# Transformer encoder layer: two SwiGLU feed-forwards, grouped attention, gated embedding projection

A Trainium2 kernel in Tile, and a series of changes to it. Each change is traced through the code, then its result is given.

Every product with a weight matrix goes through `product`: `load_pairs` loads weight rows in pieces of up to four 128-row blocks into `raw`, then the Scalar and Vector engines split them into `wh` and `wl` pairs of two blocks. Three matmuls per row block and token tile accumulate `xh*wh`, `xl*wh` and `xh*wl` into the two `acc` PSUM tiles, one for each 128-token tile. Some transposes, norm factors and other side work are queued in `later` and issued after a product's step, and `mid` issues the first token tile's epilogue during the last step of the second. The layer runs a first feed-forward, four groups of four attention heads, an output projection whose first two column blocks start on twelve of the sixteen row blocks, a second feed-forward, and a gated projection. Tile derives the semaphores from tile accesses and hands out each tag's slots in the order of first writes.

## The inputs

The reference program's inputs, by name, type and shape:

~~~text
x: float32 [1, 256, 2048]
p: float32 [1, 1, 256, 256]
ffn1_pre_g: float32 [1, 2048]
ffn1_w_gate: float32 [1, 2048, 5632]
ffn1_w_up: float32 [1, 2048, 5632]
ffn1_w_down: float32 [1, 5632, 2048]
ffn1_post_g: float32 [1, 2048]
mix_pre_g: float32 [1, 2048]
w_qkv: float32 [1, 2048, 6144]
na_rpb: float32 [1, 4, 15, 31]
out_g: float32 [1, 2048]
w_o: float32 [1, 2048, 2048]
mix_post_g: float32 [1, 2048]
ffn2_pre_g: float32 [1, 2048]
ffn2_w_gate: float32 [1, 2048, 5632]
ffn2_w_up: float32 [1, 2048, 5632]
ffn2_w_down: float32 [1, 5632, 2048]
ffn2_post_g: float32 [1, 2048]
ple_pre_g: float32 [1, 2048]
w_ple_gate: float32 [1, 2048, 2048]
w_ple_proj: float32 [1, 256, 2048]
ple_post_g: float32 [1, 2048]
~~~

## The kernel

This version passes the check below.

~~~python
from contextlib import ExitStack
import concourse.bass as bass
import concourse.tile as tile
from concourse import mybir
from concourse.masks import make_identity
from concourse._compat import with_exitstack
F32 = mybir.dt.float32
F32R = mybir.dt.float32r
AF = mybir.ActivationFunctionType
ALU = mybir.AluOpType
AX = mybir.AxisListType
PSUM = bass.MemoryType.PSUM
P = 128
D = 2048
S = 256
NT = S // P
DFF = 5632
PLE = 256
HD = 128
GW = 64
NB = 512
KB = NB // P
EPS = 1e-6
FF_GROUPS = (4, 4, 3)
SUPER = 8
MID = 3
BIG = 3.0e38
@with_exitstack
def encoder_layer(ctx: ExitStack, tc: tile.TileContext, a: dict, out: bass.AP):
    nc = tc.nc
    const = ctx.enter_context(tc.tile_pool(name="const", bufs=1))
    resid = ctx.enter_context(tc.tile_pool(name="resid", bufs=1))
    acts = ctx.enter_context(tc.tile_pool(name="acts", bufs=1))
    wpool = ctx.enter_context(tc.tile_pool(name="wpool", bufs=3))
    gpool = ctx.enter_context(tc.tile_pool(name="gpool", bufs=3))
    work = ctx.enter_context(tc.tile_pool(name="work", bufs=2))
    small = ctx.enter_context(tc.tile_pool(name="small", bufs=4))
    ps_acc = ctx.enter_context(tc.tile_pool(name="ps_acc", bufs=4, space=PSUM))
    ps_tr = ctx.enter_context(tc.tile_pool(name="ps_tr", bufs=2, space=PSUM))
    ps_o = ctx.enter_context(tc.tile_pool(name="ps_o", bufs=2, space=PSUM))
    ident = const.tile([P, P], F32, name="ident")
    make_identity(nc, ident)
    mhalf = const.tile([P, 8], F32, name="mhalf")
    nc.gpsimd.memset(mhalf, -0.5)
    def load_pairs(w, r0, nk, c0, g, piece=4):
        pairs = []
        for k0 in range(0, nk, piece):
            n = min(piece, nk - k0)
            raw = wpool.tile([P, 4, NB], F32, name="raw", bufs=3)
            rows_ = w[r0 + k0 * P : r0 + (k0 + n) * P, c0 : c0 + NB]
            raw_loads.append(nc.sync.dma_start(raw[:, :n], rows_.rearrange("(k p) n -> p k n", p=P)))
            for j in range(0, n, 2):
                wh = wpool.tile([P, 2, NB], F32R, name="wh", bufs=6)
                wl = wpool.tile([P, 2, NB], F32R, name="wl", bufs=6)
                if g is None:
                    nc.scalar.copy(wh, raw[:, j : j + 2])
                    nc.vector.tensor_tensor(wl, raw[:, j : j + 2], wh.bitcast(F32), op=ALU.subtract)
                else:
                    for i in range(2):
                        k = r0 // P + k0 + j + i
                        nc.scalar.activation(wh[:, i], raw[:, j + i], AF.Copy, scale=g[:, k : k + 1])
                        nc.vector.scalar_tensor_tensor(
                            wl[:, i], raw[:, j + i], g[:, k : k + 1], wh[:, i].bitcast(F32),
                            op0=ALU.mult, op1=ALU.subtract,
                        )
                pairs.append((wh, wl))
        return pairs
    later, raw_loads = [], []
    def product(acc, lhs, w, r0, c0, g=None, first=True, last=True, step=SUPER, ahead=None, mid=None, jobs=True):
        nk = len(lhs)
        s0 = 0
        while s0 < nk:
            n = (nk - s0) % step or step
            if ahead is not None:
                ahead()
            pairs = load_pairs(w, r0 + s0 * P, n, c0, g)
            for t in range(NT):
                tok = slice(t * P, (t + 1) * P)
                for k in range(n):
                    if mid is not None and t == NT - 1 and s0 + n == nk and k == n - MID:
                        mid()
                    wh, wl = pairs[k // 2]
                    xh, xl = lhs[s0 + k]
                    lead = first and s0 + k == 0
                    tail = last and s0 + k == nk - 1
                    nc.tensor.matmul(acc[t], xh[:, tok], wh[:, k % 2], start=lead, stop=False)
                    nc.tensor.matmul(acc[t], xl[:, tok], wh[:, k % 2], start=False, stop=False)
                    nc.tensor.matmul(acc[t], xh[:, tok], wl[:, k % 2], start=False, stop=tail)
            s0 += n
            if jobs:
                for job in later:
                    job()
                later.clear()
    def accs(name):
        return [ps_acc.tile([P, NB], F32, name=f"{name}{t}", tag="acc") for t in range(NT)]
    def gain(g, c0, name):
        t = gpool.tile([P, NB], F32, name=name, tag="gain")
        nc.sync.dma_start(t, bass.AP(tensor=g.tensor, offset=g.offset + c0, ap=[[0, P], [1, NB]]))
        return t
    def rsqrt_mean(v, n, scale):
        m = small.tile([P, 1], F32, name="m")
        r = small.tile([P, 1], F32, name="r", bufs=16)
        c = scale * scale
        nc.vector.tensor_reduce(m, v, axis=AX.X, op=ALU.add)
        nc.vector.tensor_scalar(m, m, c / n, c * EPS, op0=ALU.mult, op1=ALU.add)
        nc.gpsimd.tensor_tensor(r, m, mhalf[:, :1], op=ALU.pow)
        return r
    def squares(x, acc_col):
        sq = work.tile([P, NB], F32, name="sq", tag="sq")
        nc.scalar.activation(sq, x, AF.Square, accum_out=acc_col)
    def transposed_split(x, hi, lo, t):
        tr = ps_tr.tile([P, KB, P], F32, name="tr", tag="tr")
        for k in range(KB):
            nc.tensor.transpose(tr[:, k], x[:, k * P : (k + 1) * P], ident)
        tok = slice(t * P, (t + 1) * P)
        nc.scalar.copy(hi[:, :, tok], tr)
        nc.vector.tensor_tensor(lo[:, :, tok], tr, hi[:, :, tok].bitcast(F32), op=ALU.subtract)
    def new_split(pool, name, bufs):
        hi = pool.tile([P, KB, S], F32R, name=f"{name}_h", tag=f"{name}_h", bufs=bufs)
        lo = pool.tile([P, KB, S], F32R, name=f"{name}_l", tag=f"{name}_l", bufs=bufs)
        return hi, lo
    def rows(blocks):
        return [(hi[:, k], lo[:, k]) for hi, lo in blocks for k in range(KB)]
    h = resid.tile([P, NT, D], F32, name="h")
    row_g = const.tile([P, 5, D // P], F32, name="row_g")
    nc.sync.dma_start(row_g, a["row_gT"].rearrange("p (i k) -> p i k", i=5))
    xT = a["xT"].rearrange("(k p) s -> p k s", p=P)
    x_blocks = [new_split(acts, "u", D // NB) for _ in range(D // NB)]
    x_load = iter(range(0, D // P, 2))
    def load_x():
        k = next(x_load)
        hi, lo = (u[:, k % KB : k % KB + 2] for u in x_blocks[k // KB])
        xb = work.tile([P, 2, S], F32, name="xb", tag="hg")
        nc.sync.dma_start(xb, xT[:, k : k + 2])
        nc.scalar.copy(hi, xb)
        nc.vector.tensor_tensor(lo, xb, hi.bitcast(F32), op=ALU.subtract)
    h_load = iter(range(NT))
    def load_h():
        t = next(h_load)
        with tc.issue_after(raw_loads[-1].ins):
            nc.sync.dma_start(h[:, t], a["x"][t * P : (t + 1) * P])
    def prenorm_factor(t):
        ss = small.tile([P, D // NB], F32, name="ssh")
        for b in range(D // NB):
            squares(h[:, t, b * NB : (b + 1) * NB], ss[:, b : b + 1])
        return rsqrt_mean(ss, D, 1.0)
    def residual(fg, ssf, scale, blocks, rs):
        blocks += [new_split(acts, "u", D // NB) for _ in range(D // NB)]
        r = []
        for b0 in range(0, D // NB, 2):
            for t in range(NT):
                if b0 == 0:
                    r.append(rsqrt_mean(ssf[t], D, scale))
                for b in range(b0, b0 + 2):
                    cols = slice(b * NB, (b + 1) * NB)
                    nc.vector.scalar_tensor_tensor(
                        h[:, t, cols], fg[:, t, cols], r[t], h[:, t, cols], op0=ALU.mult, op1=ALU.add
                    )
                    transposed_split(h[:, t, cols], *blocks[b], t)
                yield
        later.append(lambda: rs.extend(prenorm_factor(t) for t in range(NT)))
    def square_sums():
        return [small.tile([P, D // NB], F32, name="ssf") for _ in range(NT)]
    def swiglu(pool, f, ssf, res, blocks, rs, g_pre, w_gate, w_up, w_down, g_post):
        lhs = rows(blocks)
        f0 = 0
        for gi, ng in enumerate(FF_GROUPS):
            hid = []
            for nb in range(f0, f0 + ng):
                gate, up = accs("gate"), accs("up")
                gs = []
                def gate_out():
                    for t in range(NT):
                        s = pool.tile([P, NB], F32, name="sig")
                        nc.scalar.activation(s, gate[t], AF.Sigmoid, scale=rs[t])
                        y = pool.tile([P, NB], F32, name="gs", bufs=3)
                        nc.vector.scalar_tensor_tensor(
                            y, gate[t], rs[t], s, op0=ALU.mult, op1=ALU.mult
                        )
                        gs.append(y)
                if rs is None:
                    product(gate, lhs, w_gate, 0, nb * NB, g=g_pre, step=2, ahead=load_x)
                    product(up, lhs, w_up, 0, nb * NB, g=g_pre, ahead=load_h)
                    rs = [prenorm_factor(t) for t in range(NT)]
                    gate_out()
                else:
                    product(gate, lhs, w_gate, 0, nb * NB, g=g_pre)
                    gate_out()
                    product(up, lhs, w_up, 0, nb * NB, g=g_pre)
                split = new_split(pool, "hid", 4)
                for t in range(NT):
                    y = pool.tile([P, NB], F32, name="hm")
                    nc.vector.scalar_tensor_tensor(y, up[t], rs[t], gs[t], op0=ALU.mult, op1=ALU.mult)
                    later.append(lambda y=y, split=split, t=t: transposed_split(y, *split, t))
                hid.append(split)
            last = gi == len(FF_GROUPS) - 1
            hrows = rows(hid)
            for b in range(D // NB):
                gp = gain(g_post, b * NB, "g_post") if last else None
                acc = accs("down")
                def down_out(t):
                    f_t = f[:, t, b * NB : (b + 1) * NB]
                    if gi == 0:
                        nc.scalar.copy(f_t, acc[t])
                    else:
                        nc.vector.tensor_tensor(f_t, f_t, acc[t], op=ALU.add)
                    if last:
                        squares(f_t, ssf[t][:, b : b + 1])
                        nc.vector.tensor_tensor(f_t, f_t, gp, op=ALU.mult)
                def mid():
                    down_out(0)
                    if last and b == D // NB - 1:
                        next(res)
                product(acc, hrows, w_down, f0 * NB, b * NB, mid=mid)
                down_out(1)
            f0 += ng
    with tc.tile_pool(name="ffn1", bufs=2) as pool:
        f = pool.tile([P, NT, D], F32, name="f", bufs=1)
        ssf, u_blocks, u_rs = square_sums(), [], []
        res = residual(f, ssf, 2.0, u_blocks, u_rs)
        swiglu(
            pool, f, ssf, res, x_blocks, None, row_g[:, 0],
            a["ffn1_w_gate"], a["ffn1_w_up"], a["ffn1_w_down"], a["ffn1_post_g"],
        )
        list(res)
    rs = u_rs
    mix = ctx.enter_context(ExitStack())
    pool = mix.enter_context(tc.tile_pool(name="mix", bufs=1))
    with ExitStack() as att:
        mconst = att.enter_context(tc.tile_pool(name="mconst", bufs=1))
        attn = att.enter_context(tc.tile_pool(name="attn", bufs=1))
        dil_bias = mconst.tile([P, NT, S], F32, name="dil_bias")
        nc.sync.dma_start(dil_bias, a["dil_bias"].rearrange("(t p) k -> p t k", p=P))
        na_mask = attn.tile([P, NT, S], F32, name="na_mask", tag="y", bufs=2)
        nc.sync.dma_start(na_mask, a["na_mask"].rearrange("(t p) k -> p t k", p=P))
        na_bias = mconst.tile([P, NT, 4, S], F32, name="na_bias")
        flip = mconst.tile([P, P], F32, name="flip")
        nc.sync.dma_start(flip, a["flip"])
        rpb = a["rpb_pad"]
        n_h, n_dr, n_dc = rpb.shape
        for t in range(NT):
            for h0 in range(0, n_h, 2):
                raw = attn.tile([P, 2, S], F32, name="na_raw", tag="pr", bufs=2)
                for j in range(2):
                    for i in range(2):
                        r = 2 * t + i
                        src = bass.AP(
                            tensor=rpb.tensor,
                            offset=rpb.offset + ((h0 + j) * n_dr + 7 - r) * n_dc,
                            ap=[[1, GW], [n_dc, S // GW], [1, GW]],
                        )
                        nc.sync.dma_start(
                            raw[i * GW : (i + 1) * GW, j].rearrange("p (a c) -> p a c", c=GW), src
                        )
                tr = ps_tr.tile([P, 2, S], F32, name="tr", tag="tr")
                nc.tensor.matmul(tr, flip, raw, start=True, stop=True)
                for j in range(2):
                    nc.vector.tensor_tensor(na_bias[:, t, h0 + j], tr[:, j], na_mask[:, t], op=ALU.add)
        rope = mconst.tile([P, NT, 2, HD], F32, name="rope")
        nc.sync.dma_start(rope, a["rope"].rearrange("(t p) c d -> p t c d", p=P))
        lhs = rows(u_blocks)
        rq = []
        def query_factor():
            for t in range(NT):
                r = small.tile([P, 1], F32, name="rq", bufs=2)
                nc.vector.tensor_scalar(r, rs[t], HD**-0.5, 0.0, op0=ALU.mult, op1=ALU.add)
                rq.append(r)
        later.append(query_factor)
        def heads_transposed(acc, fac, rotate, name):
            xT_ = attn.tile([P, KB, S], F32, name=name)
            def turn(y, t):
                tr = ps_tr.tile([P, KB, P], F32, name="tr", tag="tr")
                for k in range(KB):
                    nc.tensor.transpose(tr[:, k], y[:, k].rearrange("p a d -> p (a d)"), ident)
                nc.scalar.copy(xT_[:, :, t * P : (t + 1) * P], tr)
            for t in range(NT):
                y = attn.tile([P, KB, 2, HD // 2], F32, name="y", tag="y", bufs=2)
                src = acc[t].rearrange("p (h a d) -> p h a d", a=2, d=HD // 2)
                if rotate:
                    z = work.tile([P, KB, 2, HD // 2], F32, name="z", tag="sq")
                    cos = rope[:, t, 0].unsqueeze(1).broadcast_to([P, KB, HD])
                    nsin = rope[:, t, 1, : HD // 2].unsqueeze(1).broadcast_to([P, KB, HD // 2])
                    sin = rope[:, t, 1, HD // 2 :].unsqueeze(1).broadcast_to([P, KB, HD // 2])
                    nc.vector.scalar_tensor_tensor(
                        y.rearrange("p h a d -> p h (a d)"), acc[t].rearrange("p (h d) -> p h d", d=HD),
                        fac[t], cos, op0=ALU.mult, op1=ALU.mult,
                    )
                    nc.vector.scalar_tensor_tensor(
                        z[:, :, 0], src[:, :, 1], fac[t], nsin, op0=ALU.mult, op1=ALU.mult
                    )
                    nc.vector.scalar_tensor_tensor(
                        z[:, :, 1], src[:, :, 0], fac[t], sin, op0=ALU.mult, op1=ALU.mult
                    )
                    nc.vector.tensor_tensor(y, y, z, op=ALU.add)
                else:
                    nc.scalar.activation(y, src, AF.Copy, scale=fac[t])
                later.append(lambda y=y, t=t: turn(y, t))
            return xT_
        def attend(qT, kT, v, bias, o_split):
            for t in range(NT):
                tok = slice(t * P, (t + 1) * P)
                o = ps_o.tile([P, KB, HD], F32, name="o")
                den = small.tile([P, KB], F32, name="den")
                for h0 in range(0, KB, 2):
                    sc = ps_tr.tile([P, 2, S], F32, name="sc", tag="tr")
                    pr = attn.tile([P, 2, S], F32, name="pr", bufs=2)
                    for j in range(2):
                        hh = h0 + j
                        nc.tensor.matmul(sc[:, j], qT[:, hh, tok], kT[:, hh], start=True, stop=True)
                    for j in range(2):
                        hh = h0 + j
                        sb = attn.tile([P, S], F32, name="sb", bufs=2)
                        nmax = small.tile([P, 1], F32, name="nmax")
                        nc.vector.tensor_tensor_reduce(
                            sb, sc[:, j], bias(t, hh), -1.0, BIG,
                            op0=ALU.add, op1=ALU.min, accum_out=nmax,
                        )
                        nc.scalar.activation(
                            pr[:, j], sb, AF.Exp, bias=nmax, scale=-1.0, accum_out=den[:, hh : hh + 1]
                        )
                    pt = ps_tr.tile([P, 2, NT, P], F32, name="pt", tag="tr")
                    for j in range(2):
                        for kt in range(NT):
                            nc.tensor.transpose(pt[:, j, kt], pr[:, j, kt * P : (kt + 1) * P], ident)
                    pts = attn.tile([P, 2, NT, P], F32, name="pts", bufs=2)
                    nc.scalar.copy(pts, pt)
                    for j in range(2):
                        hh = h0 + j
                        for kt in range(NT):
                            nc.tensor.matmul(
                                o[:, hh], pts[:, j, kt], v[:, kt, hh * HD : (hh + 1) * HD],
                                start=kt == 0, stop=kt == NT - 1,
                            )
                sq = work.tile([P, KB, HD], F32, name="sq", tag="sq")
                nc.scalar.activation(sq, o, AF.Square)
                ss = small.tile([P, KB], F32, name="sso")
                nc.vector.tensor_reduce(ss, sq, axis=AX.X, op=ALU.add)
                d2 = small.tile([P, KB], F32, name="d2")
                nc.vector.scalar_tensor_tensor(d2, den, HD * EPS, den, op0=ALU.mult, op1=ALU.mult)
                nc.vector.tensor_tensor(ss, ss, d2, op=ALU.add)
                nc.vector.tensor_scalar(ss, ss, 1.0 / HD, 0.0, op0=ALU.mult, op1=ALU.add)
                ro = small.tile([P, KB], F32, name="ro")
                nc.gpsimd.tensor_tensor(ro, ss, mhalf[:, :KB], op=ALU.pow)
                on = work.tile([P, KB, HD], F32, name="on", tag="hg")
                nc.vector.tensor_tensor(
                    on, o, ro.unsqueeze(2).broadcast_to([P, KB, HD]), op=ALU.mult
                )
                on = on.rearrange("p h d -> p (h d)")
                later.append(lambda on=on, t=t: transposed_split(on, *o_split, t))
        w_na, w_dil = 4 * HD, 12 * HD
        o_blocks = []
        for g in range(4):
            if g == 0:
                c = (0, w_na, 2 * w_na)
            else:
                c = tuple(3 * w_na + i * w_dil + (g - 1) * NB for i in range(3))
            acc = accs("q")
            product(acc, lhs, a["w_qkv"], 0, c[0], g=row_g[:, 1])
            qT = heads_transposed(acc, rq, g > 0, "qT")
            acc = accs("k")
            product(acc, lhs, a["w_qkv"], 0, c[1], g=row_g[:, 1])
            kT = heads_transposed(acc, rs, g > 0, "kT")
            acc = accs("v")
            product(acc, lhs, a["w_qkv"], 0, c[2], g=row_g[:, 1])
            v = attn.tile([P, NT, NB], F32, name="v")
            for t in range(NT):
                nc.scalar.activation(v[:, t], acc[t], AF.Copy, scale=rs[t])
            o_split = new_split(pool, "hid", 4)
            if g == 0:
                bias = lambda t, hh: na_bias[:, t, hh]
            else:
                bias = lambda t, hh: dil_bias[:, t]
            attend(qT, kT, v, bias, o_split)
            o_blocks.append(o_split)
    lhs = rows(o_blocks)
    pool2 = mix.enter_context(tc.tile_pool(name="mix_f", bufs=1))
    f = pool2.tile([P, NT, D], F32, name="f")
    ssf, u_blocks, rs = square_sums(), [], []
    res = residual(f, ssf, 1.0, u_blocks, rs)
    early = 12
    def mix_out(b, acc, t, gp):
        squares(acc[t], ssf[t][:, b : b + 1])
        nc.vector.tensor_tensor(f[:, t, b * NB : (b + 1) * NB], acc[t], gp, op=ALU.mult)
    started = []
    for b in range(2):
        acc = accs("mo")
        product(acc, lhs[:early], a["w_o"], 0, b * NB, g=row_g[:, 4], last=False, jobs=b > 0)
        started.append(acc)
    for b in range(D // NB):
        gp = gain(a["mix_post_g"], b * NB, "g_post")
        acc = started[b] if b < 2 else accs("mo")
        def mid():
            mix_out(b, acc, 0, gp)
            if b == D // NB - 1:
                next(res)
        k0 = early if b < 2 else 0
        product(acc, lhs[k0:], a["w_o"], k0 * P, b * NB, g=row_g[:, 4], first=k0 == 0, mid=mid)
        mix_out(b, acc, 1, gp)
    list(res)
    mix.close()
    ffn2 = ctx.enter_context(ExitStack())
    f_pool = ffn2.enter_context(tc.tile_pool(name="f2", bufs=1, side="right"))
    p_pool = ctx.enter_context(tc.tile_pool(name="p", bufs=1))
    p_h = p_pool.tile([P, PLE // P, S], F32R, name="p_h")
    p_l = p_pool.tile([P, PLE // P, S], F32R, name="p_l")
    with tc.tile_pool(name="ffn2", bufs=2) as pool:
        pT = pool.tile([P, PLE // P, S], F32, name="pT", tag="hm")
        nc.sync.dma_start(pT, a["pT"].rearrange("(k p) s -> p k s", p=P))
        nc.scalar.copy(p_h, pT)
        nc.vector.tensor_tensor(p_l, pT, p_h.bitcast(F32), op=ALU.subtract)
        f = f_pool.tile([P, NT, D], F32, name="f")
        ssf, ple_blocks, ple_rs = square_sums(), [], []
        res = residual(f, ssf, 2.0, ple_blocks, ple_rs)
        swiglu(
            pool, f, ssf, res, u_blocks, rs, row_g[:, 2],
            a["ffn2_w_gate"], a["ffn2_w_up"], a["ffn2_w_down"], a["ffn2_post_g"],
        )
    pool = ctx.enter_context(tc.tile_pool(name="ple", bufs=1))
    p_rows = [(p_h[:, k], p_l[:, k]) for k in range(PLE // P)]
    pp = []
    for b in range(D // NB):
        acc = accs("pp")
        product(acc, p_rows, a["w_ple_proj"], 0, b * NB)
        for t in range(NT):
            y = pool.tile([P, NB], F32, name="pp", bufs=NT * D // NB)
            nc.scalar.copy(y, acc[t])
            pp.append(y)
    list(res)
    ffn2.close()
    rs = ple_rs
    lhs = rows(ple_blocks)
    z = pool.tile([P, NT, D], F32, name="z")
    ssz = square_sums()
    for b in range(D // NB):
        cols = slice(b * NB, (b + 1) * NB)
        gp = gain(a["ple_post_g"], b * NB, "g_post")
        acc = accs("pg")
        product(acc, lhs, a["w_ple_gate"], 0, b * NB, g=row_g[:, 3])
        for t in range(NT):
            s = pool.tile([P, NB], F32, name="sig", bufs=2)
            nc.scalar.activation(s, acc[t], AF.Sigmoid, scale=rs[t])
            nc.vector.tensor_tensor(s, s, pp[b * NT + t], op=ALU.mult)
            squares(s, ssz[t][:, b : b + 1])
            nc.vector.tensor_tensor(z[:, t, cols], s, gp, op=ALU.mult)
    for t in range(NT):
        r = rsqrt_mean(ssz[t], D, 1.0)
        for b in range(D // NB):
            cols = slice(b * NB, (b + 1) * NB)
            nc.vector.scalar_tensor_tensor(
                z[:, t, cols], z[:, t, cols], r, h[:, t, cols], op0=ALU.mult, op1=ALU.add
            )
            nc.sync.dma_start(out[t * P : (t + 1) * P, cols], z[:, t, cols])
def _shape_constants():
    import numpy as np
    inv = np.float32(10000.0) ** (-np.arange(0, HD, 2, dtype=np.float32) / np.float32(HD))
    ang = np.arange(S, dtype=np.float32)[:, None] * inv.astype(np.float32)[None, :]
    cos, sin = np.cos(ang).astype(np.float32), np.sin(ang).astype(np.float32)
    rope = np.stack([cos, cos, -sin, sin], axis=1).reshape(S, 2, HD)
    i, j = np.arange(S)[:, None], np.arange(S)[None, :]
    count = np.zeros((S, S), np.int64)
    for window, dil in ((128, 1), (512, 4), (2048, 16)):
        reach = window // (2 * dil)
        count += ((i - j) % dil == 0) & (np.abs(i // dil - j // dil) <= reach)
    dil_bias = np.where(count > 0, np.log(np.maximum(count, 1)), -1e30).astype(np.float32)
    qc, kc = np.arange(S)[:, None] % GW, np.arange(S)[None, :] % GW
    q0 = np.clip(qc - 8, 0, GW - 16)
    na_mask = np.where((kc >= q0) & (kc < q0 + 16), 0.0, -1e30).astype(np.float32)
    p = np.arange(P)
    flip = (p[None, :] == (p // GW * GW + GW - 1 - p % GW)[:, None]).astype(np.float32)
    return {"rope": rope, "dil_bias": dil_bias, "na_mask": na_mask, "flip": flip}
_WEIGHTS = [
    "ffn1_w_gate", "ffn1_w_up", "ffn1_w_down", "w_qkv", "w_o",
    "ffn2_w_gate", "ffn2_w_up", "ffn2_w_down", "w_ple_gate", "w_ple_proj",
]
_ROW_GAINS = ["ffn1_pre_g", "mix_pre_g", "ffn2_pre_g", "ple_pre_g", "out_g"]
_GAINS = ["ffn1_post_g", "mix_post_g", "ffn2_post_g", "ple_post_g"]
def kernel(**inputs):
    import numpy as np
    import concourse.bacc as bacc
    from concourse.bass_utils import run_bass_kernel_spmd
    x = np.asarray(inputs["x"])[0]
    arrays = {
        "x": x,
        "xT": x.T,
        "pT": np.asarray(inputs["p"])[0, 0].T,
        "row_gT": np.concatenate(
            [np.asarray(inputs[n])[0].reshape(D // P, P).T for n in _ROW_GAINS], axis=1
        ),
        "rpb_pad": np.pad(np.asarray(inputs["na_rpb"])[0], ((0, 0), (0, 0), (48, 48))),
    }
    for name in _WEIGHTS + _GAINS:
        arrays[name] = np.asarray(inputs[name])[0]
    arrays.update(_shape_constants())
    arrays = {k: np.ascontiguousarray(v) for k, v in arrays.items()}
    nc = bacc.Bacc("TRN2", target_bir_lowering=False, num_devices=1)
    aps = {
        k: nc.dram_tensor(f"in_{k}", v.shape, mybir.dt.from_np(v.dtype), kind="ExternalInput").ap()
        for k, v in arrays.items()
    }
    out = nc.dram_tensor("out", (S, D), F32, kind="ExternalOutput").ap()
    with tile.TileContext(nc) as tc:
        encoder_layer(tc, aps, out)
    r = run_bass_kernel_spmd(nc, [{f"in_{k}": v for k, v in arrays.items()}], core_ids=[0])
    return r.results[0]["out"].reshape(1, S, D)
~~~

## The check

Each version is built for the chip and then run in the instruction-level simulator with its race detector on. The run must end, and the outputs must be finite and agree with the reference within bounds. A version can fail by a data race (a PSUM bank conflict among them), a semaphore race, a deadlock, NaN or inf, wrong values, a read of memory that it has not written, or a refusal by the build. The simulator fills memory that was never written with NaN and refuses most reads of bytes that still belong to an earlier tile. Tile gives a tile its slot at its first write; tiles of one tag take their slots in the order in which the code first writes them, while other ready work may be reordered; a deadlock over slots is found when the kernel is built.

## Change 1, to the kernel above

~~~diff
--- before.py
+++ after.py
@@ -50,13 +50,13 @@
             rows_ = w[r0 + k0 * P : r0 + (k0 + n) * P, c0 : c0 + NB]
             raw_loads.append(nc.sync.dma_start(raw[:, :n], rows_.rearrange("(k p) n -> p k n", p=P)))
             for j in range(0, n, 2):
-                wh = wpool.tile([P, 2, NB], F32R, name="wh", bufs=6)
-                wl = wpool.tile([P, 2, NB], F32R, name="wl", bufs=6)
+                wh = wpool.tile([P, 2, NB], F32R, name="wh", bufs=7)
+                wl = wpool.tile([P, 2, NB], F32R, name="wl", bufs=7)
                 if g is None:
                     nc.scalar.copy(wh, raw[:, j : j + 2])
                     nc.vector.tensor_tensor(wl, raw[:, j : j + 2], wh.bitcast(F32), op=ALU.subtract)
                 else:
-                    for i in range(2):
+                    for i in range(min(2, n - j)):
                         k = r0 // P + k0 + j + i
                         nc.scalar.activation(wh[:, i], raw[:, j + i], AF.Copy, scale=g[:, k : k + 1])
                         nc.vector.scalar_tensor_tensor(
@@ -66,13 +66,12 @@
                 pairs.append((wh, wl))
         return pairs
     later, raw_loads = [], []
-    def product(acc, lhs, w, r0, c0, g=None, first=True, last=True, step=SUPER, ahead=None, mid=None, jobs=True):
+    def product(acc, lhs, w, r0, c0, g=None, first=True, last=True, steps=None, ahead=None, mid=None, jobs=True):
         nk = len(lhs)
         s0 = 0
-        while s0 < nk:
-            n = (nk - s0) % step or step
+        for n in steps or [nk % SUPER] * (nk % SUPER > 0) + [SUPER] * (nk // SUPER):
             if ahead is not None:
-                ahead()
+                ahead(s0)
             pairs = load_pairs(w, r0 + s0 * P, n, c0, g)
             for t in range(NT):
                 tok = slice(t * P, (t + 1) * P)
@@ -126,17 +125,18 @@
     nc.sync.dma_start(row_g, a["row_gT"].rearrange("p (i k) -> p i k", i=5))
     xT = a["xT"].rearrange("(k p) s -> p k s", p=P)
     x_blocks = [new_split(acts, "u", D // NB) for _ in range(D // NB)]
-    x_load = iter(range(0, D // P, 2))
-    def load_x():
-        k = next(x_load)
+    def load_x(k):
+        if k % 2:
+            return
         hi, lo = (u[:, k % KB : k % KB + 2] for u in x_blocks[k // KB])
         xb = work.tile([P, 2, S], F32, name="xb", tag="hg")
         nc.sync.dma_start(xb, xT[:, k : k + 2])
         nc.scalar.copy(hi, xb)
         nc.vector.tensor_tensor(lo, xb, hi.bitcast(F32), op=ALU.subtract)
-    h_load = iter(range(NT))
-    def load_h():
-        t = next(h_load)
+    def load_h(k):
+        t = k // KB - NT
+        if t < 0:
+            return
         with tc.issue_after(raw_loads[-1].ins):
             nc.sync.dma_start(h[:, t], a["x"][t * P : (t + 1) * P])
     def prenorm_factor(t):
@@ -179,8 +179,8 @@
                         )
                         gs.append(y)
                 if rs is None:
-                    product(gate, lhs, w_gate, 0, nb * NB, g=g_pre, step=2, ahead=load_x)
-                    product(up, lhs, w_up, 0, nb * NB, g=g_pre, ahead=load_h)
+                    product(gate, lhs, w_gate, 0, nb * NB, g=g_pre, steps=[1, 1] + [2] * 7, ahead=load_x)
+                    product(up, lhs, w_up, 0, nb * NB, g=g_pre, steps=[4] * 4, ahead=load_h)
                     rs = [prenorm_factor(t) for t in range(NT)]
                     gate_out()
                 else:
@@ -233,7 +233,9 @@
         nc.sync.dma_start(dil_bias, a["dil_bias"].rearrange("(t p) k -> p t k", p=P))
         na_mask = attn.tile([P, NT, S], F32, name="na_mask", tag="y", bufs=2)
         nc.sync.dma_start(na_mask, a["na_mask"].rearrange("(t p) k -> p t k", p=P))
-        na_bias = mconst.tile([P, NT, 4, S], F32, name="na_bias")
+        na_bias = [
+            pool.tile([P, KB, S], F32, name="na_bias", tag=f"hid_{x}", bufs=4) for x in "hl"
+        ]
         flip = mconst.tile([P, P], F32, name="flip")
         nc.sync.dma_start(flip, a["flip"])
         rpb = a["rpb_pad"]
@@ -255,7 +257,7 @@
                 tr = ps_tr.tile([P, 2, S], F32, name="tr", tag="tr")
                 nc.tensor.matmul(tr, flip, raw, start=True, stop=True)
                 for j in range(2):
-                    nc.vector.tensor_tensor(na_bias[:, t, h0 + j], tr[:, j], na_mask[:, t], op=ALU.add)
+                    nc.vector.tensor_tensor(na_bias[t][:, h0 + j], tr[:, j], na_mask[:, t], op=ALU.add)
         rope = mconst.tile([P, NT, 2, HD], F32, name="rope")
         nc.sync.dma_start(rope, a["rope"].rearrange("(t p) c d -> p t c d", p=P))
         lhs = rows(u_blocks)
@@ -367,7 +369,7 @@
                 nc.scalar.activation(v[:, t], acc[t], AF.Copy, scale=rs[t])
             o_split = new_split(pool, "hid", 4)
             if g == 0:
-                bias = lambda t, hh: na_bias[:, t, hh]
+                bias = lambda t, hh: na_bias[t][:, hh]
             else:
                 bias = lambda t, hh: dil_bias[:, t]
             attend(qT, kT, v, bias, o_split)
@@ -400,9 +402,8 @@
     mix.close()
     ffn2 = ctx.enter_context(ExitStack())
     f_pool = ffn2.enter_context(tc.tile_pool(name="f2", bufs=1, side="right"))
-    p_pool = ctx.enter_context(tc.tile_pool(name="p", bufs=1))
-    p_h = p_pool.tile([P, PLE // P, S], F32R, name="p_h")
-    p_l = p_pool.tile([P, PLE // P, S], F32R, name="p_l")
+    p_h = work.tile([P, PLE // P, S], F32R, name="p_h", tag="hg")
+    p_l = work.tile([P, PLE // P, S], F32R, name="p_l", tag="hg")
     with tc.tile_pool(name="ffn2", bufs=2) as pool:
         pT = pool.tile([P, PLE // P, S], F32, name="pT", tag="hm")
         nc.sync.dma_start(pT, a["pT"].rearrange("(k p) s -> p k s", p=P))
~~~

The change starts the first gate product with two single-row steps, deepens `wh` and `wl` to seven slots, puts `na_bias` in the `hid_h` and `hid_l` slots, and puts `p_h` and `p_l` in `hg`. Two things are to be checked: whether every single-row step reads only written parts of `raw`, `wh` and `wl`, and whether the last `o_split` can obtain the slots `na_bias` held.

With `n` of 1 the load fills `raw[:, :1]`, and `for i in range(min(2, n - j))` runs only `i` = 0, so `raw[:, 0]` is read and `wh[:, 0]` and `wl[:, 0]` are written. In `product`, `k` is 0, so `wh[:, k % 2]` and `wl[:, k % 2]` are those halves. `load_x` fills x rows 0 and 1 at `s0` = 0 and returns at `s0` = 1. The ungained path copies `raw[:, j : j + 2]`, and its products take steps of 8, 4 or 2 rows. Every read stays inside written parts.

Tag `hid_h` carries `na_bias[0]` and then four `o_split` halves, five tiles over four slots; `hid_l` carries `na_bias[1]` and four more. Each tile is 4 × 256 × 4 = 4096 bytes per partition. The readers of `na_bias` are the `tensor_tensor_reduce` calls of `attend` at `g == 0`. They need the first group's `qT` and `kT` and nothing of the fourth, so they finish and release both slots, which the fourth `o_split` then takes. `p_h` and `p_l` are the last two tiles of `hg` and fit its two slots.

Verdict: it passes the check.

Result: the version passed the check.

## Change 2, on top of change 1

~~~diff
--- before.py
+++ after.py
@@ -23,7 +23,7 @@
 EPS = 1e-6
 FF_GROUPS = (4, 4, 3)
 SUPER = 8
-MID = 3
+MID = 5
 BIG = 3.0e38
 @with_exitstack
 def encoder_layer(ctx: ExitStack, tc: tile.TileContext, a: dict, out: bass.AP):
~~~

The change raises `MID` from 3 to 5, so that `product` compares `k` with `n - 5` instead of `n - 3` when it decides where to call `mid`. Two things are to be checked: whether `k == n - MID` is met exactly once in the last step of every product given a `mid`, and whether `f` and `ssf[0]` are complete for the first token tile when `next(res)` runs.

Two kinds of product pass a `mid`. `w_down` has 16 or 12 rows, in steps `[8, 8]` or `[4, 8]`, so the last `n` is 8 and `k == n - MID` is met once, at 3. `w_o` has 16 rows for `b` of 2 and 3, again ending with 8. For `b` of 0 and 1 it has `lhs[12:]`, four rows in one step: `n - MID` is -1, and `k` runs from 0 to 3. There `mid` is never called.

The skipped `mid` holds `mix_out(b, acc, 0, gp)`. That call alone writes column `b` of `ssf[0]` and block `b` of `f[:, 0]`; the call after `product` serves token tile 1. At `b` = 3, `mid` writes column 3 and calls `next(res)`, which reaches `rsqrt_mean(ssf[t], D, scale)` with `t` = 0. Its `tensor_reduce` reads all four columns, of which only 2 and 3 were written.

Blocks 0 and 1 of `f[:, 0]` are missing too, but the instruction that reads them needs `r[0]`, so the reduction of `ssf[0]` meets unwritten memory first.

Verdict: it reads memory that it has not written, or goes out of bounds.

Result: the version read memory that it had not written, or went out of bounds.

~~~text
RuntimeError: Attempt to read data for sbuf tensor ssf_8205 (id: 1281) accessed memory that's partially uninitialized
~~~

## Change 3, on top of change 1

~~~diff
--- before.py
+++ after.py
@@ -56,7 +56,7 @@
                     nc.scalar.copy(wh, raw[:, j : j + 2])
                     nc.vector.tensor_tensor(wl, raw[:, j : j + 2], wh.bitcast(F32), op=ALU.subtract)
                 else:
-                    for i in range(min(2, n - j)):
+                    for i in range(2):
                         k = r0 // P + k0 + j + i
                         nc.scalar.activation(wh[:, i], raw[:, j + i], AF.Copy, scale=g[:, k : k + 1])
                         nc.vector.scalar_tensor_tensor(
~~~

The change makes the gain path of `load_pairs` scale and split both rows of each pair in every case, where it had stopped at the rows in the step. Two things are to be checked: whether `raw[:, j + i]` has been loaded for every `i` when `n` is 1, and whether the matmuls read only halves of `wh` and `wl` that hold rows of their step.

The first gate product has `steps=[1, 1] + [2] * 7` and a gain, so its first call of `load_pairs` has `nk` = 1. There `n` is 1, and the load writes `raw[:, :n]`, which is row 0 of a tile with four rows. The loop over `j` runs once with `j` = 0, and `for i in range(2)` runs `i` = 0 and `i` = 1. At `i` = 1, `nc.scalar.activation(wh[:, i], raw[:, j + i], AF.Copy, scale=g[:, k : k + 1])` reads `raw[:, 1]`. This is the first `raw` tile of the kernel, in a slot that nothing has filled before, so that row holds no written data.

In `product` the step's `k` takes only the value 0, so the matmuls read `wh[:, 0]` and `wl[:, 0]`, both made from the loaded row. The second halves are written from the unloaded row and never reach a matmul.

On a chip the stray values would therefore touch no output. The simulator's rule is what breaks: the activation reads a row of `raw` that was never written.

Verdict: it reads memory that it has not written, or goes out of bounds.

Result: the version read memory that it had not written, or went out of bounds.

~~~text
RuntimeError: Attempt to read data for sbuf tensor raw_117 (id: 22) accessed memory that's uninitialized
~~~

## Change 4, to the kernel above

~~~diff
--- before.py
+++ after.py
@@ -35,8 +35,8 @@
     gpool = ctx.enter_context(tc.tile_pool(name="gpool", bufs=3))
     work = ctx.enter_context(tc.tile_pool(name="work", bufs=2))
     small = ctx.enter_context(tc.tile_pool(name="small", bufs=4))
-    ps_acc = ctx.enter_context(tc.tile_pool(name="ps_acc", bufs=4, space=PSUM))
-    ps_tr = ctx.enter_context(tc.tile_pool(name="ps_tr", bufs=2, space=PSUM))
+    ps_acc = ctx.enter_context(tc.tile_pool(name="ps_acc", bufs=3, space=PSUM))
+    ps_tr = ctx.enter_context(tc.tile_pool(name="ps_tr", bufs=3, space=PSUM))
     ps_o = ctx.enter_context(tc.tile_pool(name="ps_o", bufs=2, space=PSUM))
     ident = const.tile([P, P], F32, name="ident")
     make_identity(nc, ident)
~~~

The change takes one PSUM buffer from `ps_acc`, leaving three, and gives it to `ps_tr`, which then has three. Two things are to be checked: whether the two output blocks in `started` can finish with three `acc` slots and six slots each of `wh` and `wl`, and whether the first block's `gate_out` can free a `gate` slot before `up[1]` needs it.

Each block in `started` has two `acc` tiles, and both blocks stay open (`last=False`) until the second loop adds `lhs[12:]`. In order of first write, block 0 takes two of three slots and block 1's `mo0` the third. Block 1's `mo1` waits for `mix_out` of block 0 to release one.

Block 1's twelve rows come as steps of 4 and 8, which is 2 + 4 = 6 pairs, and they take all six `wh` slots. The matmuls into `mo1` read every pair, so none is released before `mo1` has a slot. Block 0's last four rows need two further pairs, whose first write waits for a `wh` slot. Without them block 0's sums never end, its `mix_out` cannot read them, and no `acc` slot comes free. The circle is closed.

In the first block, `gate` and `up[0]` fill three slots. `gate_out` needs `rs`, which comes from `h`; the load of `h[:, 1]` follows the raw loads of `up`'s first step, whose four pairs fit in six slots. It does not depend on `up[1]`, so that place clears; the output projection deadlocks.

Verdict: it deadlocks.

Result: the version deadlocked.

~~~text
DeadlockException: Deadlock detected!
Tile g_post_8702 (needed by I-8703, InstDMACopy from kernel.py::98) is waiting for a slot of tag 'gain' of pool 'gpool' (bufs=3); all of that tag's slots are held by g_post_8448, g_post_8494, g_post_8540.
Tile wh_8452 (needed by I-8454, InstActivation from kernel.py::61) is waiting for a slot of tag 'wh' (without tag= or offset=, a tile's tag is its name) of pool 'wpool' (bufs=6); all of that tag's slots are held by wh_8322, wh_8328, wh_8374, wh_8380, wh_8388, wh_8394.
Tile mo1_8319 (needed by I-8346, InstMatmult from kernel.py::86) is waiting for a slot of tag 'acc' of pool 'ps_acc' (bufs=3); all of that tag's slots are held by mo0_8202, mo0_8318, mo1_8203.
[cut]
~~~

## Change 5, on top of change 1

~~~diff
--- before.py
+++ after.py
@@ -35,28 +35,28 @@
     gpool = ctx.enter_context(tc.tile_pool(name="gpool", bufs=3))
     work = ctx.enter_context(tc.tile_pool(name="work", bufs=2))
     small = ctx.enter_context(tc.tile_pool(name="small", bufs=4))
-    ps_acc = ctx.enter_context(tc.tile_pool(name="ps_acc", bufs=4, space=PSUM))
-    ps_tr = ctx.enter_context(tc.tile_pool(name="ps_tr", bufs=2, space=PSUM))
+    ps_acc = ctx.enter_context(tc.tile_pool(name="ps_acc", bufs=3, space=PSUM))
+    ps_tr = ctx.enter_context(tc.tile_pool(name="ps_tr", bufs=3, space=PSUM))
     ps_o = ctx.enter_context(tc.tile_pool(name="ps_o", bufs=2, space=PSUM))
     ident = const.tile([P, P], F32, name="ident")
     make_identity(nc, ident)
     mhalf = const.tile([P, 8], F32, name="mhalf")
     nc.gpsimd.memset(mhalf, -0.5)
-    def load_pairs(w, r0, nk, c0, g, piece=4):
+    def load_pairs(w, r0, nk, c0, g):
         pairs = []
-        for k0 in range(0, nk, piece):
-            n = min(piece, nk - k0)
+        for k0 in range(0, nk, 4):
+            n = min(4, nk - k0)
             raw = wpool.tile([P, 4, NB], F32, name="raw", bufs=3)
             rows_ = w[r0 + k0 * P : r0 + (k0 + n) * P, c0 : c0 + NB]
             raw_loads.append(nc.sync.dma_start(raw[:, :n], rows_.rearrange("(k p) n -> p k n", p=P)))
             for j in range(0, n, 2):
-                wh = wpool.tile([P, 2, NB], F32R, name="wh", bufs=7)
-                wl = wpool.tile([P, 2, NB], F32R, name="wl", bufs=7)
+                wh = wpool.tile([P, 2, NB], F32R, name="wh", bufs=6)
+                wl = wpool.tile([P, 2, NB], F32R, name="wl", bufs=6)
                 if g is None:
                     nc.scalar.copy(wh, raw[:, j : j + 2])
                     nc.vector.tensor_tensor(wl, raw[:, j : j + 2], wh.bitcast(F32), op=ALU.subtract)
                 else:
-                    for i in range(min(2, n - j)):
+                    for i in range(2):
                         k = r0 // P + k0 + j + i
                         nc.scalar.activation(wh[:, i], raw[:, j + i], AF.Copy, scale=g[:, k : k + 1])
                         nc.vector.scalar_tensor_tensor(
@@ -66,7 +66,9 @@
                 pairs.append((wh, wl))
         return pairs
     later, raw_loads = [], []
-    def product(acc, lhs, w, r0, c0, g=None, first=True, last=True, steps=None, ahead=None, mid=None, jobs=True):
+    def product(
+        acc, lhs, w, r0, c0, g=None, first=True, last=True, steps=None, ahead=None, mid=None, jobs=True
+    ):
         nk = len(lhs)
         s0 = 0
         for n in steps or [nk % SUPER] * (nk % SUPER > 0) + [SUPER] * (nk // SUPER):
@@ -101,7 +103,7 @@
         r = small.tile([P, 1], F32, name="r", bufs=16)
         c = scale * scale
         nc.vector.tensor_reduce(m, v, axis=AX.X, op=ALU.add)
-        nc.vector.tensor_scalar(m, m, c / n, c * EPS, op0=ALU.mult, op1=ALU.add)
+        nc.gpsimd.tensor_scalar(m, m, c / n, c * EPS, op0=ALU.mult, op1=ALU.add)
         nc.gpsimd.tensor_tensor(r, m, mhalf[:, :1], op=ALU.pow)
         return r
     def squares(x, acc_col):
@@ -179,7 +181,8 @@
                         )
                         gs.append(y)
                 if rs is None:
-                    product(gate, lhs, w_gate, 0, nb * NB, g=g_pre, steps=[1, 1] + [2] * 7, ahead=load_x)
+                    steps = [1, 1] + [2] * 7
+                    product(gate, lhs, w_gate, 0, nb * NB, g=g_pre, steps=steps, ahead=load_x)
                     product(up, lhs, w_up, 0, nb * NB, g=g_pre, steps=[4] * 4, ahead=load_h)
                     rs = [prenorm_factor(t) for t in range(NT)]
                     gate_out()
~~~

The change moves one buffer from `ps_acc` to `ps_tr`, returns `wh` and `wl` to six slots, splits both rows of every gained pair, and moves a scalar step of `rsqrt_mean` to `nc.gpsimd`. Two things are to be checked: whether every row of `raw` read in a single-row step has been loaded, and whether both blocks in `started` can finish with three `acc` slots.

In the first gate product the two steps of one row load `raw[:, :1]`, while `for i in range(2)` also reads `raw[:, 1]`. That row is not loaded, which breaks the simulator's rule; the matmuls use only `wh[:, 0]` and `wl[:, 0]`, so a chip would not be harmed. This fault needs a simulated read, whereas a deadlock over slots is found earlier, when the kernel is built.

The blocks in `started` need four `acc` tiles open, since both products have `last=False`. Block 0's two tiles and block 1's `mo0` hold the three slots; block 1's `mo1` waits. Block 1's twelve rows make steps of 4 and 8, so 2 + 4 = 6 pairs hold all six `wh` slots, and each pair still has a reader among the matmuls into `mo1`.

An `acc` slot returns only when `mix_out` has read a finished tile of block 0. Finishing needs the pairs of `lhs[12:]`, and their first `wh` waits for one of the six held slots. Those wait for `mo1`, and `mo1` waits for block 0, so no step can proceed.

Verdict: it deadlocks.

Result: the version deadlocked.

~~~text
DeadlockException: Deadlock detected!
Tile g_post_8711 (needed by I-8712, InstDMACopy from kernel.py::99) is waiting for a slot of tag 'gain' of pool 'gpool' (bufs=3); all of that tag's slots are held by g_post_8457, g_post_8503, g_post_8549.
Tile wh_8461 (needed by I-8463, InstActivation from kernel.py::61) is waiting for a slot of tag 'wh' (without tag= or offset=, a tile's tag is its name) of pool 'wpool' (bufs=6); all of that tag's slots are held by wh_8331, wh_8337, wh_8383, wh_8389, wh_8397, wh_8403.
Tile mo1_8328 (needed by I-8355, InstMatmult from kernel.py::87) is waiting for a slot of tag 'acc' of pool 'ps_acc' (bufs=3); all of that tag's slots are held by mo0_8211, mo0_8327, mo1_8212.
[cut]
~~~
